# A change to a kernel

A Trainium2 kernel in Tile. Each change is traced through the code before it is run; then its result is given, and at the end why.

## The inputs

From the reference program:

~~~python
D_MODEL = 1024
BATCH = 1
SEQ = 2048
DEPTH = 1
PLE_DIM = 256
D_MIX = D_MODEL
W_GRP = D_MIX // 4
N_HEADS_GRP = 4
HEAD_DIM = W_GRP // N_HEADS_GRP
GMLP_CHUNK = 128
RGLRU_CONV = 4
RGLRU_C = 8.0
HGRN_CHUNK = 64
POOL_WINDOWS = (2, 4, 8, 16)
D_FF = 2816
FFN_CONV = 3
EPS = 1e-6
COLS_A = 2 * W_GRP
COLS_B = 2 * W_GRP
COLS_C = 4 * W_GRP
COLS_D = W_GRP
OFF_B = COLS_A
OFF_C = OFF_B + COLS_B
OFF_D = OFF_C + COLS_C
D_PROJ = OFF_D + COLS_D
kernel_name = "hymba_style_gmlp_rglru_hgrn2_pool_hybrid"
~~~

The reference program's inputs, by name, type and shape:

~~~text
x: float32 [1, 2048, 1024]
p: float32 [1, 1, 2048, 256]
norm1_g: float32 [1, 1024]
w_in: float32 [1, 1024, 2304]
a_ln_g: float32 [1, 256]
a_ln_b: float32 [1, 256]
a_ws: float32 [1, 4, 128, 128]
a_bs: float32 [1, 4, 128]
b_conv_w: float32 [1, 4, 256]
b_conv_b: float32 [1, 256]
b_wa: float32 [1, 4, 64, 64]
b_ba: float32 [1, 256]
b_wx: float32 [1, 4, 64, 64]
b_bx: float32 [1, 256]
b_lam: float32 [1, 256]
c_lb: float32 [1, 256]
c_norm_g: float32 [1, 64]
d_w: float32 [1, 4, 64, 64]
d_scale: float32 [1, 256]
w_out: float32 [1, 1024, 1024]
norm2_g: float32 [1, 1024]
w_up: float32 [1, 1024, 5632]
ffn_conv_w: float32 [1, 3, 5632]
ffn_conv_b: float32 [1, 5632]
w_down: float32 [1, 2816, 1024]
norm3_g: float32 [1, 1024]
w_pe: float32 [1, 256, 1024]
w_pg: float32 [1, 1024, 1024]
final_g: float32 [1024]
~~~

## The kernel

This version passes the check below. Parts that the changes do not touch are left out, as marked.

~~~python
import itertools
from contextlib import ExitStack
from types import SimpleNamespace
import numpy as np
import concourse.bass as bass
import concourse.tile as tile
from concourse import mybir
from concourse.masks import make_identity
from concourse._compat import with_exitstack
F32 = mybir.dt.float32
F32R = mybir.dt.float32r
BF16 = mybir.dt.bfloat16
# ... lines 13 to 16 left out
P = 128
D = 1024
KD = 8
C = 512
NT = 4
FF = 2816
NJ = FF // P
EPS = 1e-6
ZCOL = dict(f0=1280, f1=1408, q0=1024, q1=1152, xb0=512, xb1=640, d0=2048, d1=2176,
            gb0=768, gb1=896, g0=1792, g1=1920, u0=0, u1=128)
ZB = list(ZCOL)
W_Z = {n: i for i, n in enumerate(ZB)}
W_IV = 14
W_OUT = W_IV + 4
W_UP = W_OUT + 8
W_DN = W_UP + 2 * NJ
W_PG = W_DN + NJ
W_PE = W_PG + 8
W_ALL = W_PE + 2
CN = {}
_n = 0
for _name, _w in (("g1", 8), ("g2", 8), ("g3", 8), ("cw", 8), ("cb", 2), ("ba", 2), ("bx", 2), ("lam", 2),
                  ("clb", 2), ("cng", 1), ("ds", 2), ("lg", 2), ("lb", 2), ("fg", 8), ("fw", 132), ("fb", 44)):
    CN[_name] = _n
    _n += _w
NCOL = _n
NK = NJ // 2
AB11, AB12, AB22, AB21, AT2, AT1 = range(6)
DOWN = ("P1", "P6", "P7", "P5", "P3", "P4", "P2", "P2")
@with_exitstack
def trunk(ctx: ExitStack, tc: tile.TileContext, x, pT, wpk, cols, bd, wsT, bsr, masks, invd, out):
    nc = tc.nc
    V, S, G, T = nc.vector, nc.scalar, nc.gpsimd, nc.tensor
    NCH = x.shape[0]
    cst = ctx.enter_context(tc.tile_pool(name="cst", bufs=1))
    sm = ctx.enter_context(tc.tile_pool(name="sm", bufs=2))
    wp = ctx.enter_context(tc.tile_pool(name="wp", bufs=2))
    pm = ctx.enter_context(tc.tile_pool(name="pm", bufs=2, space=PSUM))
    pa = ctx.enter_context(tc.tile_pool(name="pa", bufs=4, space=PSUM))
    px = ctx.enter_context(tc.tile_pool(name="px", bufs=2, space=PSUM))
# ... lines 57 to 62 stand in the diff
    mhalf = cst.tile([P, 32], F32, tag="mhalf", name="mhalf")[:, :16]
    G.memset(mhalf, -0.5)
    ones = cst.tile([P, P], F32, tag="ones", name="ones")
    V.memset(ones, 1.0)
    onesr = cst.tile([P, P], F32R, tag="onesr", name="onesr")
    V.tensor_copy(onesr, ones)
    def cc(name, i=0, n=1):
        return col[:, CN[name] + i:CN[name] + i + n]
    ctx.enter_context(tc.manual_schedule(engines={nc.tensor.engine}))
    order = []
    for c in range(NCH):
        order += [W_Z[n] for n in ("f0", "f1", "q0", "q1")] + [W_IV + i for i in range(4)]
        order += [W_Z[n] for n in ("xb0", "xb1", "d0")]
# ... lines 76 to 81 stand in the diff
    for c in range(NCH):
        order += [W_PG + hf * 4 + kp for hf in range(2) for kp in range(4)]
    order = order[:-4]
    wq, wr, hks, NX = [], [], [], []
    wpos = [0, 0, 0]
    def w_new():
        return wp.tile([P, D], F32, tag="wr", name="wr", bufs=3)
    def w_raw(i, parts=1):
        raw = w_new()
        w = D // parts
        for n in range(parts):
            nc.sync.dma_start(raw[:, n * w:(n + 1) * w], wpk[i, :, n * w:(n + 1) * w])
        return raw
    def w_part(*src):
        raw = w_new()
        for n, (i, h) in enumerate(src):
            nc.sync.dma_start(raw[:, n * C:(n + 1) * C], wpk[i, :, h * C:(h + 1) * C])
        return raw
    def d_load(p, kk):
        r0, r1 = W_DN + 2 * kk, W_DN + 2 * kk + 1
        return dict(P1=lambda: [w_part((r0, 1))], P2=lambda: [w_part((r0, 0))], P4=lambda: [w_part((r1, 1))],
                    P5=lambda: [w_raw(r1)], P7=lambda: [w_part((r0, 1), (r1, 0))],
                    P6=lambda: [w_raw(r1), w_part((r0, 1))], P3=lambda: [w_raw(r1), w_raw(r0)])[p]()
    def d_left(p, t):
        a, a2 = t[0][:, :C], t[0][:, C:]
        if p in ("P5", "P6", "P3"):
            V.tensor_tensor(a, a, a2, op=ALU.add)
        if p == "P7":
            V.tensor_tensor(a, a, a2, op=ALU.subtract)
        if p == "P6":
            V.tensor_tensor(a, a, t[1][:, :C], op=ALU.subtract)
        if p == "P3":
            b = t[1][:, :C]
            V.tensor_tensor(b, b, t[1][:, C:], op=ALU.add)
            V.tensor_tensor(a, b, a, op=ALU.subtract)
        hi, lo = w_tile(name="wh")[:, :C], w_tile(name="wl")[:, :C]
        S.activation(hi, a, AF.Copy)
        V.tensor_tensor(lo, a, hi.bitcast(F32), op=ALU.subtract)
# ... lines 120 to 126 stand in the diff
        wpos[0] += 1
    def w_tile(dt=F32R, name="wh"):
        return wp.tile([P, D], dt, tag=name, name=name, bufs=4)
    def w_hl(raw, parts=1, eng=None):
        hi, lo = w_tile(name="wh"), w_tile(name="wl")
        w = D // parts
        for i in range(parts):
            S.activation(hi[:, i * w:(i + 1) * w], raw[:, i * w:(i + 1) * w], AF.Copy)
        for i in range(parts):
            sl = slice(i * w, (i + 1) * w)
            (eng or V).tensor_tensor(lo[:, sl], raw[:, sl], hi[:, sl].bitcast(F32), op=ALU.subtract)
        return hi, lo
    def w_up(g, v):
        H = D // 2
        a11, a12, a21, a22 = g[:, :H], g[:, H:], v[:, :H], v[:, H:]
        x1 = w_hl(g)
        sa = hks[1].tile([P, D], F32, tag="sw", name="sa", bufs=1)
        s2, s1 = sa[:, :H], sa[:, H:]
        V.tensor_tensor(s1, a21, a22, op=ALU.add)
        V.tensor_tensor(s2, s1, a11, op=ALU.subtract)
        x2 = w_hl(sa)
        V.tensor_tensor(s2, a12, s2, op=ALU.subtract)
        V.tensor_tensor(s1, a11, a21, op=ALU.subtract)
        hl = [hks[1].tile([P, H], F32R, tag=t, name=t, bufs=1) for t in ("w5h", "w5l")]
# ... lines 151 to 180 stand in the diff
        while ready():
            w_load_to(wpos[1] + 1)
            w_split(eng)
        n = wpos[1]
        w_load_to(n + (1 if is_up(n) else 2))
    def w_next(expect):
        w_ahead()
        return w_take(expect)
    def w_take(expect):
        wpos[2] += 1
        i, hi, lo = wq.pop(0)
        assert i == expect, (i, expect)
        return hi, lo
    def hkt(name):
        return hks[0].tile([P, C], F32R, tag="hk", name=name)
    def split(src, name, eng=None, mk=None):
        mk = mk or hkt
        hi = mk(name + "h")
        S.activation(hi, src, AF.Copy)
        lo = mk(name + "l")
        (eng or G).tensor_tensor(lo, src, hi.bitcast(F32), op=ALU.subtract)
        return hi, lo
    def block_k(ps, w, hT, k, terms=((1, 0), (0, 1), (0, 0))):
        ks = slice(k * P, (k + 1) * P)
        for i, (a, b) in enumerate(terms):
            T.matmul(ps, w[a][:, ks], hT[k][b], start=(k == 0 and i == 0), stop=(k == KD - 1 and i == 2))
    def block(wi, hT):
        wh, wl = w_next(wi)
        ps = pm.tile([P, C], F32, tag="mm", name="mm")
        for k in range(KD):
            block_k(ps, (wh, wl), hT, k)
        return ps
    def moving(acc, wi, act, first, last, tokens=False, ts=slice(0, C)):
        mul4(acc, w_next(wi), act, first, last, tokens, ts)
    def mul4(acc, w, act, first, last, tokens=False, ts=slice(0, C)):
        wh, wl = w
        for i in range(4):
            for k in range(2):
                ah, al = (a[:, ts] for a in act[k])
                f, l = first and k == 0, last and k == 1
                sl = slice(i * P, (i + 1) * P)
                if tokens:
                    wsl = slice(k * C, (k + 1) * C)
                    T.matmul(acc[i], al[:, sl], wh[:, wsl], start=f, stop=False)
                    T.matmul(acc[i], ah[:, sl], wl[:, wsl], start=False, stop=False)
                    T.matmul(acc[i], ah[:, sl], wh[:, wsl], start=False, stop=l)
                else:
                    wsl = slice(k * C + i * P, k * C + (i + 1) * P)
                    T.matmul(acc[i][:, ts], wl[:, wsl], ah, start=f, stop=False)
                    T.matmul(acc[i][:, ts], wh[:, wsl], al, start=False, stop=False)
                    T.matmul(acc[i][:, ts], wh[:, wsl], ah, start=False, stop=l)
    def acc4(n=NT):
        return [pa.tile([P, C], F32, tag="acc", name="acc") for _ in range(n)]
    def acc2():
        return [pm.tile([P, C], F32, tag="mm", name="mm") for _ in range(2)]
    banks = itertools.cycle((0, 0, 0, 0, 1, 1, 0, 0, 0, 0, 1, 1))
    def acc6():
        return [(pm.tile([P, C], F32, tag="mm", name="mm") if next(banks) else
                 pa.tile([P, C], F32, tag="acc", name="acc")) for _ in range(4)]
    def acc8():
        return acc2() + acc4() + [px.tile([P, C], F32, tag="mx", name="mx") for _ in range(2)]
    def n_new(nsum, rb, tmp, diag, hl=None):
        t = nsum()
        return SimpleNamespace(sum=t, sums=[t], hl=hl, hls=None, rbt=rb, tmp=tmp, diag=diag, n=0, rtag="rs", late=False)
    def n_sq(N, xb, pool=False):
        sq = N.tmp() if N.n else N.sum
        if pool:
            G.tensor_tensor(sq, xb, xb, op=ALU.mult)
# ... lines 249 to 253 left out
    def n_split(N, eng=None):
        N.hls = split(N.sum, "ns", eng, N.hl)
    def n_ss(N, whole=False, eng=None):
        nt = N.sums[0].shape[1] // P
        ps = px.tile([P, C], F32, tag="mx", name="mx")
        ms = sm.tile([P, 16], F32, tag="ms", name="ms")[:, :nt]
        if N.hls:
            for i, t in enumerate(N.hls):
                T.matmul(ps, onesr, t, start=(i == 0), stop=(i == 1))
            dg = N.tmp().rearrange("p (a b) -> p a b", a=nt)
            V.tensor_tensor(dg, ps.rearrange("p (a b) -> p a b", a=nt),
                            ident.unsqueeze(1).broadcast_to([P, nt, P]), op=ALU.mult)
            V.tensor_reduce(ms, dg, axis=mybir.AxisListType.X, op=ALU.add)
            V.tensor_scalar(ms, ms, 1.0 / D, EPS, op0=ALU.mult, op1=ALU.add)
        else:
            for i in range(nt):
                for t in N.sums:
                    T.matmul(ps[:, i:i + 1], t[:, i * P:(i + 1) * P], ones[:, 0:1], start=(t is N.sums[0]),
                             stop=(t is N.sums[-1]))
            V.tensor_scalar(ms, ps[:, :nt], 1.0 / D, EPS, op0=ALU.mult, op1=ALU.add)
        N.r = sm.tile([P, nt], F32, tag=N.rtag, name="rs", bufs=NCH if N.rtag == "rx" else 2)
        G.tensor_tensor(N.r, ms, mhalf[:, :nt], op=ALU.pow)
        if not N.late:
            n_diag(N, whole, eng)
    def n_diag(N, whole=False, eng=None, tag="r"):
# ... lines 279 to 291 left out
        V.tensor_tensor(rl, r, rh.bitcast(F32), op=ALU.subtract)
        N.d = [(onesr, diag(rh.bitcast(F32), V, F32R)), (onesr, diag(rl, eng or G, F32R))]
    def n_rb(N, psum=False):
        n = N.d[0][1].shape[1]
        ps = px.tile([P, C], F32, tag="mx", name="mx")[:, :n]
        for i, (o, d) in enumerate(N.d):
            T.matmul(ps, o, d, start=(i == 0), stop=(i == len(N.d) - 1))
        N.rb = ps
        if not psum:
            N.rb = N.rbt()[:, :n]
            S.activation(N.rb, ps, AF.Copy)
    def rb_pair(pr, rbp, nd):
        for i in range(2):
            N = NX[2 * pr + i]
            N.diag = nd
            N.rbt = lambda i=i: rbp[:, i]
            n_diag(N, False, V, "rx")
            n_rb(N)
        return rbp
    def n_gain(N, xb, gname, k):
        a = N.tmp()
        V.scalar_tensor_tensor(a, xb, cc(gname, k), N.rb, op0=ALU.mult, op1=ALU.mult)
        return a
    def n_out(N, xb, gname, k, hkt=None, eng=None):
        return split(n_gain(N, xb, gname, k), "hT", eng, hkt)
    def gained(ps, g, name):
        hi = hkt(name + "h")
        S.activation(hi, ps, AF.Identity, scale=g)
        lo = hkt(name + "l")
        V.scalar_tensor_tensor(lo, ps, g, hi.bitcast(F32), op0=ALU.mult, op1=ALU.subtract)
        return hi, lo
    with ExitStack() as st:
        hk = st.enter_context(tc.tile_pool(name="hk", bufs=28))
# ... lines 325 to 375 left out
        def n_new1(tag="qk"):
            sr = mt("s4", "nl", [P, 2, 16 + C])
            ta = mt("s2", "na", [P, 2, 16 + C])
            tb = mt(tag, "nb")
            tmp = itertools.cycle([ta[:, 0, :C], ta[:, 1, :C], tb[:, 0], tb[:, 1]])
            dg = iter([mt(f"kg{i}", "nd", [P, C], dt=F32R) for i in range(2)])
            hl = iter(())
            if tag == "qk":
                t = mt("xc", "ns", dt=F32R)
                hl = iter([t[:, 0], t[:, 1]])
            return n_new(lambda: sr[:, 0, :C], lambda: sr[:, 1, :C], lambda: next(tmp), lambda dt: next(dg),
                         lambda name: next(hl))
        def c_f(st, fb, ps=None):
# ... lines 389 to 397 left out
        def c_q(st, fb, ps=None):
# ... lines 399 to 474 left out
                ps = pa.tile([P, 2, 2, P], F32, tag="acc", name="acc")
# ... lines 476 to 482 left out
                pkv = pa.tile([P, 2, 2, P], F32, tag="acc", name="acc")
# ... lines 484 to 500 left out
                pso = pa.tile([P, 2, 2, P], F32, tag="acc", name="acc")
# ... lines 502 to 650 left out
                ps = pa.tile([P, C], F32, tag="acc", name="acc")
# ... lines 652 to 681 left out
        def d_in(st, fb):
# ... lines 683 to 696 left out
            lo, up = hs(0), hs(1)
# ... lines 698 to 714 left out
                ps = pa.tile([P, C], F32, tag="acc", name="acc")
                bdmm(ps, 4 + fb, st.ps[fb])
                st.mix[6 + fb] = gained(ps, cc("ds", fb), "mx")
        with tc.manual_schedule(engines={nc.vector.engine, nc.scalar.engine}):
# ... lines 719 to 732 left out
            psf = [pa.tile([P, C], F32, tag="acc", name="acc") for _ in range(2)]
# ... lines 734 to 762 left out
            def scaled(i, ps):
                zs[i] = half("zs")
                V.tensor_tensor(zs[i], ps, N.rb, op=ALU.mult)
# ... lines 766 to 770 left out
            psq.append(block(W_Z["q1"], u1))
# ... lines 772 to 774 left out
            h1 += [n_out(N, xs0[k], "g1", k, eng=V) for k in (2, 3)]
# ... lines 776 to 781 left out
            for h in range(4):
                G.affine_select(out=ws[:, h, :], in_=ws[:, h, :], pattern=[[1, P]], compare_op=ALU.is_ge, fill=0.0,
                                base=0, channel_multiplier=-1)
        bds = [c1.tile([P, 6 * P], F32R, tag=t, name=t) for t in ("bdh", "bdl")]
        S.activation(bds[0], bdr, AF.Copy)
        G.tensor_tensor(bds[1], bdr, bds[0].bitcast(F32), op=ALU.subtract)
        carry = SimpleNamespace(hb=halo_b, hprev=hprev, hd=halo_d)
        sidx = [0]
        for c in range(NCH):
            if c:
# ... lines 792 to 794 left out
                n_ss(NX[c - 1])
# ... lines 796 to 800 left out
            for i, blk in enumerate(blocks):
# ... lines 802 to 830 left out
            more = c + 1 < NCH
# ... lines 832 to 842 left out
            if not more:
                dg = itertools.cycle((0, 1))
                def rb0(i):
                    NX[i].diag = lambda dt: mt(f"kg{next(dg)}", "nd", [P, C], dt=dt)
                    n_diag(NX[i], False, V, "rx")
                    n_rb(NX[i], True)
                steps += [lambda: rb0(0), lambda: rb0(1)]
            if more:
                steps += [lambda: n_ss(N), lambda: n_rb(N)]
                steps += [lambda ks=ks: h1.extend([n_out(N, xs[k], "g1", k) for k in ks])
                          for ks in ((0, 1), (2, 3), (4, 5), (6,), (7,))]
            NX.append(n_new(lambda: sm.tile([P, C], F32, tag="xsum", name="xsum", bufs=1), None, lambda: half("xsq"), None))
            NX[c].rtag, NX[c].late = "rx", True
            for hf in range(2):
                acc = acc4() if hf == 0 else acc2() + acc4(2)
                for i, kp in enumerate((3, 1, 2, 0)):
                    moving(acc, W_OUT + hf * 4 + kp, st.mix[2 * kp:2 * kp + 2], kp == 3, kp == 0)
                    if steps:
                        steps.pop(0)()
                for i in range(4):
                    k = hf * 4 + i
                    xo = xp.tile([P, C], F32, tag="xo", name="xo", bufs=4)
                    nc.sync.dma_start(xo, x[c, :, k])
                    V.tensor_tensor(xo, xo, acc[i], op=ALU.add)
                    nc.sync.dma_start(x1d[c, :, k], xo)
                    n_sq(NX[c], xo)
    with ExitStack() as st:
        c2 = st.enter_context(tc.tile_pool(name="c2", bufs=1, reuse_waits="tile"))
        c3 = st.enter_context(tc.tile_pool(name="c3", bufs=1, reuse_waits="tile"))
        hks.append(c2)
        st.enter_context(tc.manual_schedule(engines={nc.sync.engine}))
        NP = NCH // 2
        hal = c3.tile([P, 2 * NJ, 2], F32, tag="hal", name="hal")
        G.memset(hal, 0.0)
        def At(name, shape=(P, 2, C), dt=F32):
            return c3.tile(list(shape), dt, tag="A", name=name, bufs=6)
        def Ht(name, shape=(P, 2, C), dt=F32):
            return c2.tile(list(shape), dt, tag="hx", name=name, bufs=28)
        def tt(name, dt=F32, tag="t", bufs=4):
            return c2.tile([P, C], dt, tag=tag, name=name, bufs=bufs)
        def gt(name, dt=F32):
            return tt(name, dt, "g", 8)
        def nd(dt):
            return tt("nd", dt)
        def n_new2():
            return n_new(lambda: gt("nsum"), lambda: gt("rb"), lambda: tt("nt"), nd, lambda name: tt(name, F32R))
        def hl2(src, mk, eng=None, name="h"):
            hi = mk(name + "h", dt=F32R)
            S.activation(hi, src, AF.Copy)
            lo = mk(name + "l", dt=F32R)
            (eng or V).tensor_tensor(lo, src, hi.bitcast(F32), op=ALU.subtract)
            return hi, lo
        def halves(hl):
            return [tuple(t[:, i] for t in hl) for i in range(2)]
        def load_p(c):
            raw = At("pr")
            nc.sync.dma_start(raw, pT[:, :, c * C:(c + 1) * C])
            hi, lo = [[gt("p", F32R) for _ in range(2)] for _ in range(2)]
            for k in range(2):
# ... lines 902 to 918 stand in the diff
        def h2_rows(pr, kb):
            rows = []
            for k in (kb, kb + 4):
                r = At("hr")
# ... lines 923 to 947 stand in the diff
            for kb in range(4):
                ks = slice(kb * P, (kb + 1) * P)
                for n, (a, b) in enumerate(((1, 0), (0, 1), (0, 0))):
                    T.matmul(ps, w[a][:, ks], h[kb][b], start=(first and kb == 0 and n == 0),
                             stop=(last and kb == 3 and n == 2), skip_group_check=True)
        def acc1():
            return pa.tile([P, C], F32, tag="acc", name="acc")
        t1s = {}
        def up_blocks(j, w, ops, pend, cg, cv, halo, lt, rt):
            a = pm.tile([P, C], F32, tag="mm", name="mm")
            prod(a, w["A11"], ops["B11"], True, False)
            halo(cg, 0, S.activation(cg[:, lt], a, AF.Copy))
            if pend:
                pend()
            b = acc1()
            prod(b, w["A12"], ops["B21"], True, True)
            V.tensor_tensor(cg[:, lt], cg[:, lt], b, op=ALU.add)
            prod(a, w["S2"], ops["T2"], False, False)
            S.activation(cg[:, rt], a, AF.Copy)
            e = acc1()
            prod(e, w["S1"], ops["T1"], True, False)
            prod(a, w["S3"], ops["T3"], False, True)
            halo(cv, 1, S.activation(cv[:, lt], a, AF.Copy))
            V.tensor_tensor(cv[:, rt], cv[:, lt], e, op=ALU.add)
            c = acc1()
# ... lines 973 to 980 stand in the diff
            cg, cv = rows
            lt, rt = slice(2, 2 + C), slice(2 + C, 2 + 2 * C)
            def halo(r, e, after):
                with tc.issue_after(after.ins):
                    S.activation(r[:, :2], hal[:, 2 * j + e], AF.Copy)
# ... lines 986 to 991 stand in the diff
                seven = ((a, "A11", "B11"), (b, "A12", "B21"), (f, "S4", "B22"), (c, "A22", "T4"), (a2, "S2", "T2"),
                         (e, "S1", "T1"), (a3, "S3", "T3"))
                for kb in range(4):
                    ks = slice(kb * P, (kb + 1) * P)
                    for ps, l, h in seven:
# ... lines 997 to 1002 stand in the diff
                V.tensor_tensor(cg[:, rt], cg[:, lt], a2, op=ALU.add)
                V.tensor_tensor(cv[:, lt], cg[:, rt], a3, op=ALU.add)
                V.tensor_tensor(cg[:, lt], cg[:, lt], b, op=ALU.add)
                V.tensor_tensor(cv[:, rt], cv[:, lt], e, op=ALU.add)
                V.tensor_tensor(cv[:, lt], cv[:, lt], c, op=ALU.add)
                V.tensor_tensor(cg[:, rt], cg[:, rt], e, op=ALU.add)
                V.tensor_tensor(cg[:, rt], cg[:, rt], f, op=ALU.add)
            else:
                a, e = up_blocks(j, w, ops, pend, cg, cv, halo, lt, rt)
            def conv(r, e):
                ch = j + e * NJ
                w0, w1, w2 = (cc("fw", t * 44 + ch) for t in range(3))
                if pr + 1 < NP:
                    G.tensor_copy(hal[:, 2 * j + e], r[:, 2 * C:])
                y = At("y", (P, 2 * C))
                S.activation(y, r[:, 2:], AF.Identity, bias=cc("fb", ch), scale=w2)
# ... lines 1019 to 1030 stand in the diff
                l, r = yg[:, :C], yg[:, C:]
                t = tt("ts")
                if j < NK:
                    V.tensor_tensor(t, r, l, op=ALU.subtract)
                    t1s[kk] = t
                    st = ((AB11, l), (AB12, r), (AT1, t))
                else:
                    V.tensor_tensor(t, r, t1s.pop(kk), op=ALU.subtract)
# ... lines 1039 to 1044 stand in the diff
            nc.sync.dma_start(t, x1d[X.c, :, 2 * i:2 * i + 2])
            X.xt.append(t)
            X.xs += [t[:, e] for e in range(2)]
        RIGHT = dict(P1=(AB11,), P2=(AB21,), P3=(AB22,), P4=(AB21, AT2), P5=(AT1,), P6=(AT2,), P7=(AB22, AB12))
        def d_right(p, kk, q=None):
            src = [At("ar") for _ in RIGHT[p]]
            for t, o in zip(src, RIGHT[p]):
                if q is None:
                    nc.sync.dma_start(t, actd[kk, :, o])
                else:
                    nc.sync.dma_start(t[:, 0], actd[kk, :, o, q])
            if q is None:
                if len(src) > 1:
                    V.tensor_tensor(src[0], src[0], src[1], op=ALU.subtract)
                return halves(hl2(src[0], Ht, V, "a"))
            t = Ht("a1", dt=F32R)
            S.activation(t[:, 0], src[0][:, 0], AF.Copy)
            V.tensor_tensor(t[:, 1], src[0][:, 0], t[:, 0].bitcast(F32), op=ALU.subtract)
            return [(t[:, 0], t[:, 1])]
        def d_prod(p, accs, qs, first, last, sides=()):
            sides = list(sides)
            for kk in range(NK):
                cur = ahead.pop(0)
                d_ahead()
                w = w_next((p, kk))
                for n, q in enumerate(qs):
                    for i in range(4):
                        for m, (a, b) in enumerate(((1, 0), (0, 1), (0, 0))):
# ... lines 1073 to 1080 left out
        def d_ahead():
            while len(ahead) < 3:
                e = next(rights, None)
                if e is None:
                    break
                ahead.append(d_right(*e))
        def add(X, k, ps):
            V.tensor_tensor(X.xs[k], X.xs[k], ps, op=ALU.add)
        def down(Xs):
# ... lines 1090 to 1092 left out
            def acc():
# ... lines 1094 to 1100 left out
            a = acc()
# ... lines 1102 to 1108 left out
            a = acc()
# ... lines 1110 to 1113 left out
            a = acc()
# ... lines 1115 to 1118 left out
            side = [lambda: None, lambda: n_ss(Xs[1].N), lambda: None, lambda: n_rb(Xs[1].N), lambda: None,
                    lambda: n_ss(Xs[3].N), lambda: None, lambda: n_rb(Xs[3].N)]
# ... lines 1121 to 1133 left out
        def h3_piece(X, kp, mk=At):
            a = At("h3")
            for e in range(2):
                V.scalar_tensor_tensor(a[:, e], X.xs[2 * kp + e], cc("g3", 2 * kp + e), X.N.rb, op0=ALU.mult, op1=ALU.mult)
            return halves(hl2(a, mk, name="h3"))
# ... lines 1139 to 1142 left out
        def load_pe(X, k):
            t = At("pl")
            for e in range(2):
                nc.sync.dma_start(t[:, e], ppd[X.c, k + e])
            return t
        pieces = iter([(c, kp) for c in (1, 3, 0, 2) for kp in range(4)])
        def h3_next():
            e = next(pieces, None)
            if e is not None:
                Xs[e[0]].h3.append(h3_piece(Xs[e[0]], e[1], Ht))
        def gates(X, mh, sides):
            pl = [load_pe(X, mh * 4), load_pe(X, mh * 4 + 2)]
            acc = acc6()
            for kp in range(4):
                moving(acc, W_PG + mh * 4 + kp, X.h3[kp], kp == 0, kp == 3)
# ... lines 1158 to 1161 left out
            for i in range(4):
                k = mh * 4 + i
                t = tt("tg")
                S.activation(t, acc[i], AF.Tanh, scale=0.5)
                gate(X.xs[k], t, pl[i // 2][:, i % 2], lambda xv: n_sq(X.NF, xv))
        outs = []
        def fin(X, N, ks, ts=slice(0, C), later=False):
            for k in ks:
                for e in range(2):
                    xv = X.xt[k][:, e, ts]
                    V.scalar_tensor_tensor(xv, xv, cc("fg", 2 * k + e), N.rb, op0=ALU.mult, op1=ALU.mult)
                outs.append((out[X.c, :, 2 * k:2 * k + 2, ts], X.xt[k][:, :, ts]))
            if not later:
                fin_out()
        def fin_out():
            while outs:
                nc.sync.dma_start(*outs.pop(0))
        js = [j + e * NK for j in range(NK) for e in range(2)]
        nothing = lambda: None
        def get_p(pr, i):
            pts[2 * pr + i] = load_p(2 * pr + i)
        pts = {}
        rows = h2_rows(0, 0)
# ... lines 1185 to 1214 stand in the diff
        down(Xs)
        P0 = None
        for c in (1, 3, 0):
            X = Xs[c]
            X.NF = n_new2()
            s0 = [nothing, nothing, nothing, lambda P0=P0: n_ss(P0.NF)] if P0 else []
            s1 = [nothing, lambda P0=P0: n_rb(P0.NF), lambda P0=P0: fin(P0, P0.NF, range(4), later=True)] if P0 else []
            if c == 1:
                s0 = [lambda: sums(2, range(4)), lambda: n_ss(Xs[0].N), lambda: sums(2, range(4, 8)), lambda: n_rb(Xs[0].N)]
                s1 = [lambda: n_split(Xs[2].N, V), nothing, lambda: n_ss(Xs[2].N), nothing]
            if c == 3:
                s0[0] = lambda: n_rb(Xs[2].N)
            if c == 0:
                s0[1] = fin_out
            gates(X, 0, s0)
            gates(X, 1, s1)
            n_split(X.NF, V)
            P0 = X
# ... lines 1233 to 1235 left out
        def w_stay(i):
            raw = w_raw(W_PG + 4 + i)
            wt.extend(halves(hl2(raw.rearrange("p (a b) -> p a b", a=2), Ht, V, "wt")))
        s0 = [lambda: w_stay(0), lambda: w_stay(1), lambda: (w_stay(2), w_stay(3), fin_out()), lambda: n_ss(P0.NF)]
# ... lines 1240 to 1247 left out
        acc = acc2() + acc4(2)
        for ti in range(2):
            ts = slice(ti * 256, ti * 256 + 256)
            sums = [NF.sum[:, ts]]
            NT_ = SimpleNamespace(sums=sums, hls=None, rbt=NF.rbt, diag=NF.diag, rtag="rs", late=False)
            def sq(xv):
                t = NF.tmp()[:, ts]
                S.activation(t, xv, AF.Square)
                if ti and i == 3:
                    sums.append(t)
                else:
                    V.tensor_tensor(sums[0], sums[0], t, op=ALU.add)
            for i in range(4):
                for k in range(KD):
                    sl = slice(i * P, (i + 1) * P)
                    for j, (a, b) in enumerate(((1, 0), (0, 1), (0, 0))):
                        T.matmul(acc[i][:, ts], wt[k][a][:, sl], h3[k][b][:, ts], start=(k == 0 and j == 0),
                                 stop=(k == KD - 1 and j == 2))
                t = tt("tg")[:, ts]
                S.activation(t, acc[i][:, ts], AF.Tanh, scale=0.5)
                gate(X.xs[4 + i][:, ts], t, pe[i][:, ts], sq)
                if ti and i == 0:
                    n_ss(N0)
                if ti and i == 1:
                    n_rb(N0)
                    fin(X, N0, range(2), slice(0, 256))
                if ti and i == 2:
                    fin(X, N0, range(2, 4), slice(0, 256))
# ... lines 1276 to 1278 left out
        n_ss(N, True)
        n_rb(N, True)
        fin(X, N, range(4), ts)
def layout(x, p, norm1_g, w_in, a_ln_g, a_ln_b, a_ws, a_bs, b_conv_w, b_conv_b, b_wa, b_ba, b_wx, b_bx, b_lam, c_lb,
           c_norm_g, d_w, d_scale, w_out, norm2_g, w_up, ffn_conv_w, ffn_conv_b, w_down, norm3_g, w_pe, w_pg, final_g):
    A = lambda t: np.asarray(t)
    x = A(x)[0]
    SEQ = x.shape[0]
    w_in, w_out, w_up, w_down, w_pe, w_pg = (A(t)[0] for t in (w_in, w_out, w_up, w_down, w_pe, w_pg))
    def blk(w, c0):
        return w.reshape(KD, P, -1)[:, :, c0:c0 + P].transpose(1, 0, 2).reshape(P, D)
    def mov(w, kp, c0):
        return w.reshape(-1, P, w.shape[1])[2 * kp:2 * kp + 2, :, c0:c0 + C].transpose(1, 0, 2).reshape(P, D)
# ... lines 1292 to 1294 left out
    t += [mov(w_out, kp, hf * C) for hf in range(2) for kp in range(4)]
    t += [blk(w_up, j * P + e * FF) for j in range(NJ) for e in range(2)]
    dn = w_down.reshape(NJ, P, 2, C)
# ... lines 1298 to 1300 left out
    t += [mov(w_pg, kp, hf * C) for hf in range(2) for kp in range(4)]
    t += [mov(w_pe, 0, hf * C) for hf in range(2)]
# ... lines 1303 to 1310 left out
    for i, w in enumerate((b_wa, b_wx, d_w)):
# ... lines 1312 to 1324 left out
    for g, w in enumerate((2, 4, 8, 16)):
# ... lines 1326 to 1328 left out
    r = dict(x=xT, pT=pT, wpk=wpk, cols=cols, bd=bd, wsT=wsT, bsr=bsr,
# ... lines 1330 to 1332 left out
def kernel(**inputs):
# ... lines 1334 to 1338 left out
    for name in _INS:
        a = lay[name]
        arrays[f"in_{name}_dram"] = a
        args.append(nc.dram_tensor(f"in_{name}_dram", a.shape, mybir.dt.from_np(a.dtype), kind="ExternalInput").ap())
# ... lines 1343 to 1348 left out
    return np.ascontiguousarray(res.transpose(0, 3, 2, 1)).reshape(1, shape[0] * C, D)
~~~

## The check

Each version is built for the chip and then run in the instruction-level simulator with its race detector on. The run must end, and the outputs must be finite and agree with the reference within bounds. A version can fail by a data race, a semaphore race, a deadlock, NaN or inf, wrong values, a read of memory that it has not written, or a refusal by the build. The simulator fills memory that was never written with NaN and refuses most reads of bytes that still belong to an earlier tile. Tile gives a tile its slot at its first write; tiles of one tag take their slots in the order in which the code first writes them, while other ready work may be reordered; a deadlock over slots is found when the kernel is built.

## Change 1, to the kernel above

~~~diff
--- before.py
+++ after.py
@@ -57,6 +57,9 @@
     x1d = tc.dram_tile([NCH, P, KD, C], F32, name="x1d")
     actd = tc.dram_tile([NK, P, 6, NCH // 2, C], F32, name="actd")
     ppd = tc.dram_tile([NCH, KD, P, C], F32, name="ppd")
+    wsd = tc.dram_tile([W_UP + 2, 2, P, D], F32, name="wsd")
+    usd = tc.dram_tile([6, P, D], F32, name="usd")
+    u5d = tc.dram_tile([2, P, D // 2], F32, name="u5d")
     col = cst.tile([P, 256], F32, tag="col", name="col")[:, :NCOL]
     ident = cst.tile([P, P], F32, tag="ident", name="ident")
     make_identity(nc, ident)
@@ -76,6 +79,10 @@
         order += [W_Z[n] for n in (("d1", "gb0") if c else ("gb0", "d1"))]
         order += [W_Z[n] for n in ("gb1", "g0", "g1", "u0", "u1")]
         order += [W_OUT + hf * 4 + kp for hf in range(2) for kp in (3, 1, 2, 0)]
+    w_stores, w_hold = [], []
+    kept = {i: i for i in range(W_UP)}
+    kept.update({W_PE + i: W_UP + i for i in range(2)})
+    kept["u", 0] = None
     for pr in range(NCH // 2):
         order += [W_PE, W_PE + 1] + [("u", j + e * NK) for j in range(NK) for e in range(2)]
     order += [(p, kk) for p in DOWN for kk in range(NK)]
@@ -120,7 +127,9 @@
         return hi, lo
     def w_load(parts=1):
         e = order[wpos[0]]
-        if isinstance(e, tuple):
+        if e in kept and e in order[:wpos[0]]:
+            wr.append(None)
+        elif isinstance(e, tuple):
             wr.append([w_raw(W_UP + 2 * e[1] + i) for i in range(2)] if e[0] == "u" else d_load(*e))
         else:
             wr.append(w_raw(e, parts))
@@ -151,30 +160,60 @@
         S.activation(hl[0], a22, AF.Copy)
         V.tensor_tensor(hl[1], a22, hl[0].bitcast(F32), op=ALU.subtract)
         x3 = w_hl(sa)
-        def part(x, i):
-            return tuple(t[:, i * H:(i + 1) * H] for t in x)
-        return dict(A11=part(x1, 0), A12=part(x1, 1), S2=part(x2, 0), S1=part(x2, 1), S4=part(x3, 0),
-                    S3=part(x3, 1), A22=tuple(hl))
+        return x1, x2, x3, hl
     def is_up(n):
         return n < len(order) and isinstance(order[n], tuple) and order[n][0] == "u"
+    def u_parts(x1, x2, x3, w5):
+        def part(x, i):
+            return tuple(t[:, i * (D // 2):(i + 1) * (D // 2)] for t in x)
+        return dict(A11=part(x1, 0), A12=part(x1, 1), S2=part(x2, 0), S1=part(x2, 1), S4=part(x3, 0),
+                    S3=part(x3, 1), A22=tuple(w5))
     def w_split(eng=None, parts=1):
         raw = wr.pop(0)
         n = wpos[1]
-        if is_up(n):
-            wq.append((order[n], w_up(*raw), None))
-        elif isinstance(order[n], tuple):
-            wq.append((order[n],) + d_left(order[n][0], raw))
+        e = order[n]
+        if raw is None:
+            if is_up(n):
+                x = [(w_tile(name="wh"), w_tile(name="wl")) for _ in range(3)]
+                w5 = [hks[1].tile([P, D // 2], F32R, tag=t, name=t, bufs=1) for t in ("w5h", "w5l")]
+                for i, t in enumerate(x[0] + x[1] + x[2]):
+                    nc.sync.dma_start(t.bitcast(F32), usd[i])
+                for i, t in enumerate(w5):
+                    nc.sync.dma_start(t.bitcast(F32), u5d[i])
+                wq.append((e, u_parts(*x, w5), None))
+            else:
+                hl = w_tile(name="wh"), w_tile(name="wl")
+                for i, t in enumerate(hl):
+                    nc.sync.dma_start(t.bitcast(F32), wsd[kept[e], i])
+                wq.append((e,) + hl)
+        elif is_up(n):
+            *x, w5 = w_up(*raw)
+            if e in kept:
+                for i, t in enumerate(x[0] + x[1] + x[2]):
+                    w_stores.append((usd[i], t.bitcast(F32)))
+                for i, t in enumerate(w5):
+                    w_stores.append((u5d[i], t.bitcast(F32)))
+            wq.append((e, u_parts(*x, w5), None))
+        elif isinstance(e, tuple):
+            wq.append((e,) + d_left(e[0], raw))
         else:
-            eng = eng or (V if (order[n] >= W_IV or n < 16) and n != 5 else G)
-            wq.append((order[n],) + w_hl(raw, parts, eng))
+            eng = eng or (V if (e >= W_IV or n < 16) and n != 5 else G)
+            hl = w_hl(raw, parts, eng)
+            if e in kept:
+                for i, t in enumerate(hl):
+                    nc.sync.dma_start(wsd[kept[e], i], t.bitcast(F32))
+            wq.append((e,) + hl)
         wpos[1] += 1
+    def w_one():
+        w_load_to(wpos[1] + 1)
+        w_split()
     def w_load_to(n):
         while wpos[0] < len(order) and wpos[0] < n:
             w_load()
     def w_ahead(eng=None):
         def ready():
             n = wpos[1]
-            if n == len(order):
+            if n == len(order) or n in w_hold:
                 return False
             u = is_up(n)
             return n < wpos[2] + (2 if u else 3) and (not u or len(hks) > 1)
@@ -902,17 +941,19 @@
                 S.activation(hi[k], raw[:, k], AF.Copy)
                 V.tensor_tensor(lo[k], raw[:, k], hi[k].bitcast(F32), op=ALU.subtract)
             return list(zip(hi, lo))
-        def pe_products(pr, pts, stores):
-            for hf in range(2):
-                w = w_next(W_PE + hf)
-                for e in range(2):
-                    c = 2 * pr + e
-                    acc = acc6()
-                    mul4(acc, w, pts[e], True, True)
-                    for i in range(4):
-                        t = tt("pe")
-                        S.activation(t, acc[i], AF.Copy)
-                        stores.append((ppd[c, hf * 4 + i], t))
+        def pe_products(c, hf, w, stores=None):
+            acc = acc6()
+            mul4(acc, w, pts[c], True, True)
+            def out(n):
+                for i in n:
+                    t = tt("pe")
+                    S.activation(t, acc[i], AF.Copy)
+                    st = (ppd[c, hf * 4 + i], t)
+                    if stores is None:
+                        nc.sync.dma_start(*st)
+                    else:
+                        stores.append(st)
+            return out
         def flush(stores):
             for _ in range(4):
                 nc.sync.dma_start(*stores.pop(0))
@@ -923,25 +964,27 @@
                 nc.sync.dma_start(r, x1d[2 * pr:2 * pr + 2, :, k].rearrange("c p t -> p c t"))
                 rows.append(r)
             return rows
-        def h2_kb(rows, kb, rbp, ops):
+        def h2_kb(rows, kb, rbp, ops, part=(0, 1)):
             b1, b2 = rows
-            for r, k in zip(rows, (kb, kb + 4)):
-                for o, rb in rbp:
-                    V.scalar_tensor_tensor(r[:, o], r[:, o], cc("g2", k), rb, op0=ALU.mult, op1=ALU.mult)
-            b11 = Ht("b11", dt=F32R)
-            S.activation(b11[:, 0], b1[:, 0], AF.Copy)
-            V.tensor_tensor(b11[:, 1], b1[:, 0], b11[:, 0].bitcast(F32), op=ALU.subtract)
-            ops["B11"].append((b11[:, 0], b11[:, 1]))
-            for n, o in zip(("B21", "B22"), halves(hl2(b2, Ht, V, "b2"))):
-                ops[n].append(o)
-            V.tensor_tensor(b1[:, 0], b1[:, 1], b1[:, 0], op=ALU.subtract)
-            V.tensor_tensor(b1[:, 1], b2[:, 1], b1[:, 1], op=ALU.subtract)
-            V.tensor_tensor(b2[:, 1], b2[:, 1], b1[:, 0], op=ALU.subtract)
-            V.tensor_tensor(b2[:, 0], b2[:, 0], b2[:, 1], op=ALU.subtract)
-            for n, o in zip(("T4", "T2"), halves(hl2(b2, Ht, V, "tb"))):
-                ops[n].append(o)
-            for n, o in zip(("T1", "T3"), halves(hl2(b1, Ht, V, "ta"))):
-                ops[n].append(o)
+            if 0 in part:
+                for r, k in zip(rows, (kb, kb + 4)):
+                    for o, rb in rbp:
+                        V.scalar_tensor_tensor(r[:, o], r[:, o], cc("g2", k), rb, op0=ALU.mult, op1=ALU.mult)
+                b11 = Ht("b11", dt=F32R)
+                S.activation(b11[:, 0], b1[:, 0], AF.Copy)
+                V.tensor_tensor(b11[:, 1], b1[:, 0], b11[:, 0].bitcast(F32), op=ALU.subtract)
+                ops["B11"].append((b11[:, 0], b11[:, 1]))
+                for n, o in zip(("B21", "B22"), halves(hl2(b2, Ht, V, "b2"))):
+                    ops[n].append(o)
+            if 1 in part:
+                V.tensor_tensor(b1[:, 0], b1[:, 1], b1[:, 0], op=ALU.subtract)
+                V.tensor_tensor(b1[:, 1], b2[:, 1], b1[:, 1], op=ALU.subtract)
+                V.tensor_tensor(b2[:, 1], b2[:, 1], b1[:, 0], op=ALU.subtract)
+                V.tensor_tensor(b2[:, 0], b2[:, 0], b2[:, 1], op=ALU.subtract)
+                for n, o in zip(("T4", "T2"), halves(hl2(b2, Ht, V, "tb"))):
+                    ops[n].append(o)
+                for n, o in zip(("T1", "T3"), halves(hl2(b1, Ht, V, "ta"))):
+                    ops[n].append(o)
         def new_ops():
             return {n: [] for n in ("B11", "B21", "B22", "T1", "T2", "T3", "T4")}
         def prod(ps, w, h, first, last):
@@ -973,8 +1016,8 @@
             prod(c, w["A22"], ops["T4"], True, True)
             V.tensor_tensor(cv[:, lt], cv[:, lt], c, op=ALU.add)
             return a, e
-        def up(pr, j, ops, pend, by_k=False):
-            w = w_next(("u", j))[0]
+        def up(pr, j, ops, pend, by_k=False, hook=()):
+            w = (w_take if hook else w_next)(("u", j))[0]
             rows = []
             for e in range(2):
                 rows.append(At("cr", (P, 2 + 2 * C)))
@@ -986,6 +1029,8 @@
             if by_k:
                 if pend:
                     pend()
+                if hook:
+                    hook[0]()
                 a, a2 = acc2()
                 b, e, c, f = acc4()
                 a3 = px.tile([P, C], F32, tag="mx", name="mx")
@@ -997,6 +1042,8 @@
                         for n, (i, o) in enumerate(((1, 0), (0, 1), (0, 0))):
                             T.matmul(ps, w[l][i][:, ks], ops[h][kb][o], start=(kb == 0 and n == 0),
                                      stop=(kb == 3 and n == 2), skip_group_check=True)
+                if hook:
+                    hook[1]()
                 cp = S.activation(cg[:, lt], a, AF.Copy)
                 halo(cg, 0, cp)
                 halo(cv, 1, cp)
@@ -1019,12 +1066,7 @@
                 V.scalar_tensor_tensor(y, r[:, 1:1 + 2 * C], w1, y, op0=ALU.mult, op1=ALU.add)
                 V.scalar_tensor_tensor(y, r[:, 0:2 * C], w0, y, op0=ALU.mult, op1=ALU.add)
                 return y
-            yv = conv(cv, 1)
-            def finish():
-                if not by_k:
-                    prod(e, w["S4"], ops["B22"], False, True)
-                    V.tensor_tensor(cg[:, rt], cg[:, rt], e, op=ALU.add)
-                yg = conv(cg, 0)
+            def act(yg, yv):
                 S.activation(yg, yg, AF.Gelu_apprx_tanh)
                 V.tensor_tensor(yg, yg, yv, op=ALU.mult)
                 kk = j % NK
@@ -1039,6 +1081,18 @@
                     st = ((AB21, l), (AB22, r), (AT2, t))
                 for o, v in st:
                     nc.sync.dma_start(actd[kk, :, o, pr], v)
+            if hook:
+                def conv2():
+                    yv = conv(cv, 1)
+                    yg = conv(cg, 0)
+                    return lambda: act(yg, yv)
+                return conv2
+            yv = conv(cv, 1)
+            def finish():
+                if not by_k:
+                    prod(e, w["S4"], ops["B22"], False, True)
+                    V.tensor_tensor(cg[:, rt], cg[:, rt], e, op=ALU.add)
+                act(conv(cg, 0), yv)
             return finish
         def load_x(X, i):
             t = Ht("x2")
@@ -1185,30 +1239,62 @@
         rbp = [(e, NX[e].rb) for e in range(2)]
         for i in range(2):
             get_p(0, i)
-        for pr in range(NP):
-            ops, stores = new_ops(), []
-            rows = [rows, h2_rows(pr, 1)]
-            if pr:
-                pend()
-            pend = None
-            pe_products(pr, [pts[2 * pr + i] for i in range(2)], stores)
-            for kb in range(4):
-                if kb < 2:
-                    rows.append(h2_rows(pr, kb + 2))
-                h2_kb(rows[kb], kb, rbp, ops)
-                flush(stores)
-            for n, j in enumerate(js):
-                pend = up(pr, j, ops, pend, n == 0 or (pr + 1 < NP and n == NJ - 1))
-                if pr == 0 and n == 2:
-                    n_ss(NX[NCH - 1])
-                if pr + 1 < NP:
-                    if n == 16:
-                        r = c2.tile([P, 2, C], F32, tag="rbp", name="rbp", bufs=1)
-                        rbp = [(slice(0, 2), rb_pair(pr + 1, r, nd))]
-                    if n in (18, 20):
-                        get_p(pr + 1, (n - 18) // 2)
-            if pr + 1 < NP:
-                rows = h2_rows(pr + 1, 0)
+        ops, stores, pend = new_ops(), [], None
+        rows = [rows, h2_rows(0, 1)]
+        for hf in range(2):
+            w = w_next(W_PE + hf)
+            for c in range(2):
+                pe_products(c, hf, w, stores)(range(4))
+        for kb in range(4):
+            if kb < 2:
+                rows.append(h2_rows(0, kb + 2))
+            h2_kb(rows[kb], kb, rbp, ops)
+            flush(stores)
+        for st in w_stores:
+            nc.sync.dma_start(*st)
+        w_hold.append(wpos[2] + NJ)
+        for n, j in enumerate(js[:-1]):
+            pend = up(0, j, ops, pend, n == 0)
+            if n == 2:
+                n_ss(NX[NCH - 1])
+            if n == 16:
+                r = c2.tile([P, 2, C], F32, tag="rbp", name="rbp", bufs=1)
+                rbp = [(slice(0, 2), rb_pair(1, r, nd))]
+            if n in (18, 20):
+                get_p(1, (n - 18) // 2)
+        with tc.manual_schedule(engines={nc.vector.engine, nc.scalar.engine}):
+            ops2, rows = new_ops(), []
+            def before():
+                rows.append(h2_rows(1, 0))
+                w_one()
+            def after():
+                h2_kb(rows[0], 0, rbp, ops2)
+                rows.append(h2_rows(1, 1))
+            w_hold.clear()
+            conv2 = up(0, js[-1], ops, pend, True, (before, after))
+            w_one()
+            w = w_take(W_PE)
+            pe_products(2, 0, w)(range(4))
+            ev = pe_products(3, 0, w)
+            act = conv2()
+            ev(range(2))
+            act()
+            ev(range(2, 4))
+            w_one()
+            w_load()
+            w = w_take(W_PE + 1)
+            pe_products(2, 1, w)(range(4))
+            h2_kb(rows[1], 1, rbp, ops2, (0,))
+            ev = pe_products(3, 1, w)
+            ev(range(2))
+            h2_kb(rows[1], 1, rbp, ops2, (1,))
+            ev(range(2, 4))
+            for kb in (2, 3):
+                rows.append(h2_rows(1, kb))
+                h2_kb(rows[kb], kb, rbp, ops2)
+        pend = None
+        for n, j in enumerate(js):
+            pend = up(1, j, ops2, pend, n == 0)
         d_ahead()
         pend()
         Xs = [SimpleNamespace(c=c, xt=[], xs=[], h3=[], N=n_new2()) for c in range(NCH)]
~~~

### Trace

1. Hunks in order.
   - DRAM tiles `wsd` [28,2,P,D] (W_UP = 14+4+8 = 26), `usd` [6,P,D] and `u5d` [2,P,512] are added.
   - `w_stores`, `w_hold` and `kept` are added. `w_load` appends None for a repeated kept entry.
   - `w_split` reads kept halves back into tags `wh`/`wl` (4 slots each) and `w5h`/`w5l` (1 each), or stores them on first use.
   - `w_ahead` honours a hold.
   - `pe_products` handles one chunk and half (tags `mm`, `acc`, `t`). `h2_kb` gains parts (tags `A` 6, `hx` 28).
   - `up` gains hooks. The pair loop is unrolled, with Vector and Scalar manual at the seam.

2. Do the indices and names agree? Keys 0..25 map to themselves and W_PE, W_PE+1 map to 26, 27, so `wsd` has 28 rows. `("u", 0)` maps to None, but that branch never indexes `wsd`. `*x, w5 = w_up(*raw)` gives three (hi, lo) tuples and one list. `x[0] + x[1] + x[2]` yields six tiles on both the store and load sides, in one order. `u_parts` cuts 512-wide halves as `part` did. This closes.

3. Are the saved bytes written before their reads? A None needs `e in order[:wpos[0]]`, and splits follow order, so the first split of e, with its store, is traced before the readback. For `usd`, let p be the first W_PE position. `w_next(W_PE + 1)` has wpos[2]=p+1, and entry p+2 satisfies p+2 < p+3, so `("u",0)` is split there. `for st in w_stores` then issues all eight stores. The readback comes 22 ups later. These are tiles of the context, whose accesses are tracked; the skill's completion-semaphore rule for a dependent DMA is carried by generated waits.

4. Could the u0 halves be overwritten before their delayed store? The next `w_ahead` is inside `up(0, 0)`, after the stores, and no split occurs in the kb loop. The slots cannot be reassigned between. Rebinding `st` does not disturb the `with`, whose exit is already bound, and no later printed line of that section uses the stack name.

5. The hold. After both W_PE takes wpos[2]=p+2, so the hold is p+24, pair 1's W_PE. First trip: u11 at p+3 < p+4 is split. At the 21st trip wpos[2]=p+22, and p+23 (`("u",21)`) is split. Entry p+24 is held, and `w_load_to(p+26)` adds two Nones. Then `w_take(("u",21))` finds its entry, giving wpos[2]=p+24. Three `w_one` calls split p+24, p+25 and p+26. The second finds its None present, and the third loads u0's None. `w_load()` then fetches u11's raw pair at p+27. Every assertion on the expected entry matches.

6. `wh` slots at the seam. Live: u10's three (trip n=20) and u21's three in four slots. u21 takes one free slot plus u10's first two, freed by up20. u10's third (S4) is read by `prod(e, w["S4"], ...)` in pend. `before` calls `w_one` after `pend()`, so W_PE takes that slot. W_PE+1 takes one of u21's after its matmuls. u0 takes the other two and W_PE's, whose readers `pe_products(2,0)` and `(3,0)` are already traced. `w5h` waits for u21's A22. No wait points forward.

7. Does the next split, u11, block on u0 before `up(1,0)`? It needs two of u0's slots and is traced ahead of the matmuls. That call lies outside the manual Vector/Scalar block, so Vector and Scalar evacuations can overtake it. Only raw loads of it are on the manual sync queue. No cycle.

8. `hx`: one kb makes 1+2+2+2 = 7 tiles, four make 28. `after` writes pair 1's first seven after up21's matmuls are traced. With kb outermost, kb 0's operands are free once their products end. Those matmuls need PSUM freed by up20 and pend, not by `h2_kb`. Vector's `h2_kb` before the evacuations therefore finishes.

9. `A` (6 slots): pr3, yg20, hr0 pair, hr1 pair, cg21, cv21, yv21, yg21. At `conv2` the live ones are hr1 (2), cg, cv, yv, yg: exactly six. hr0 died in `after`; pr3 and yg20's stores precede. Rows 2 come after `act()` and both parts of `h2_kb(rows[1])`. This closes.

10. Tag `t` (4 slots) is the sharpest point. pend20 leaves `t1s[10]` live until `act()`. `pe_products(2,0)` then wants four tiles on manual Scalar before the Gelu inside `act`. Would the fourth wait for the held slot, making a cycle? Only if slots rotated strictly. `load_x` holds sixteen `hx` tiles through `down`, while `d_right` creates far more than 28 others; strict rotation could not build that, so a free slot is taken. Here the fourth takes the first `pe` tile's slot once its store ends; the direct `nc.sync.dma_start(*st)` is already queued. No deadlock.

11. PSUM at the seam. `banks` gives four acc6 calls for pair 0, then mm,mm,acc,acc; acc,acc,mm,mm; acc×4; mm,mm,acc,acc. For (2,0), the mm tiles wait for reads of a and a2, and acc for b, e, c, f, all traced. (3,0)'s mm wait for (2,0)'s copies. (2,1)'s four acc need `ev(range(2))`, also earlier on Scalar. (3,1) needs copies earlier than it. No bank holds two live tiles.

12. Sync order is pend stores, hr0, W_PE read, hr1, W_PE+1 read, PE stores, `act` stores, u0 reads, u11 raws. Each waits only on work traced before it. `pts[2]` and `pts[3]` come from n=18 and n=20, both inside `js[:-1]`. G's `hal` copy is still in `conv`.

13. Operand legality. The readback writes an F32R tile through `bitcast(F32)` from an F32 DRAM tile. Both sides are one dtype, so the skill's limit of casting DMAs to GpSimd is not met. The bits are those ScalarE and VectorE or GpSimd rounded earlier, so values are unchanged. Whether the builder also inspects an F32R matmul operand's producer, the Trainium skill does not say.

14. Values. `h2_kb` runs part 0 before part 1 on rows[1], keeping the old sequence, and ops2 fills in kb order 0..3. `act` still pops `t1s[10]` once. `rbp` at n=16 serves pair 1. The numbers match the old version.

15. Nothing found fails. The riskiest accesses are the F32 readback into F32R operands and the four `t` tiles around `t1s[10]`. The first closes on equal dtypes and saved rounded bits; the second on the free slot and the queued `nc.sync.dma_start(*st)`. The forecast is a pass, with a build objection to the readback as the main remainder.

Verdict before the run: it passes the check (chance of passing: 76 in 100).

### Result

The version passed the check.

## Why change 1 passed

A near version deadlocked:

~~~text
DeadlockException: Deadlock detected!
Tile acc_9734 (needed by I-9748, InstMatmult from kernel.py::268) is waiting for a slot of tag 'acc' (without tag= or offset=, a tile's tag is its name) of pool 'pa' (bufs=4); all of that tag's slots are held by acc_9683, acc_9684, acc_9685, acc_9686.
Tile wh_9658 (needed by I-9660, InstActivation from kernel.py::143) is waiting for a slot of tag 'wh' (without tag= or offset=, a tile's tag is its name) of pool 'wp' (bufs=4); all of that tag's slots are held by wh_9411, wh_9541, wh_9543, wh_9545.
[cut]
~~~

From that version to this one:

~~~diff
--- before.py
+++ after.py
@@ -80,5 +80,5 @@
         order += [W_Z[n] for n in ("gb1", "g0", "g1", "u0", "u1")]
         order += [W_OUT + hf * 4 + kp for hf in range(2) for kp in (3, 1, 2, 0)]
-    w_stores = []
+    w_stores, w_hold = [], []
     kept = {i: i for i in range(W_UP)}
     kept.update({W_PE + i: W_UP + i for i in range(2)})
@@ -214,5 +214,5 @@
         def ready():
             n = wpos[1]
-            if n == len(order):
+            if n == len(order) or n in w_hold:
                 return False
             u = is_up(n)
@@ -1253,4 +1253,5 @@
         for st in w_stores:
             nc.sync.dma_start(*st)
+        w_hold.append(wpos[2] + NJ)
         for n, j in enumerate(js[:-1]):
             pend = up(0, j, ops, pend, n == 0)
@@ -1270,4 +1271,5 @@
                 h2_kb(rows[0], 0, rbp, ops2)
                 rows.append(h2_rows(1, 1))
+            w_hold.clear()
             conv2 = up(0, js[-1], ops, pend, True, (before, after))
             w_one()
~~~

The weak place is which entry each of the three manual `w_one()` calls splits. Let p be the first `W_PE` position. `w_hold.append(wpos[2] + NJ)` holds p+24, so the calls split `W_PE`, `W_PE + 1` and `("u", 0)`. All three are kept, so only sync-queue loads fill them. `w_load()` fetches only the raw data of `("u", 11)`; its Scalar splits come in `up(1, ...)`, outside the manual Vector/Scalar block.

Without the hold, the `w_next` of n = 20 has `wpos[2]` = p+22. It already splits p+24, since p+24 < p+25. Every later `w_one()` moves on by one, and the third splits `("u", 11)` through `w_hl`. The message fits: `wh_9658` waits at an `InstActivation`. By trace order, `wh_9411` is likely `W_PE + 1`, and `wh_9541`, `wh_9543` and `wh_9545` are `("u", 0)`.

`acc_9683` to `acc_9686` are likely `pe_products(2, 1, w)`. Their copies stand behind that activation in Scalar's manual order. `acc_9734`, likely of `pe_products(3, 1, w)`, needs one of them. Its matmuls must read `W_PE + 1` before that slot frees, which closes the cycle.

The deciding rule comes from code and message: an engine kept in written order must not wait for a slot whose release depends, even through another engine, on its own later instructions.

The trace in hindsight. The forecast was right. Step 5 decided it, with p+24 held and the three `w_one` calls landing on p+24, p+25 and p+26. Step 7 added that the split of `("u", 11)` lies outside the manual Vector/Scalar block. The trace never said what happens without the hold, so the Scalar, `wh` and `acc` cycle stayed unnamed. Step 12 is slightly off: it lists the PE stores before the `act` stores, but `ev(range(2, 4))` of `pe_products(3, 0, w)` is called after `act()`, so two of those stores follow them; each still waits only on earlier work. Step 10 inferred free-slot choice from other passing code, and step 13 left open the builder's view of an F32R operand filled by DMA. The pass settles that this build and simulator accept both; it shows nothing about the chip, which was not run.

To carry over. When explicit calls replace a look-ahead inside a manually scheduled section, count which entry each call handles. Check that none puts a slot-waiting instruction on an engine ahead of the evacuations that free that slot.
